# A change to a kernel

A Trainium2 kernel in raw Bass. Each change is traced through the code before it is run; then its result is given, and at the end why.

## The inputs

From the reference program:

~~~python
D_MODEL = 1024
BATCH = 1
SEQ = 512
DEPTH = 1
DEC_BATCH = 1
DEC_SEQ = 32
PAST_LEN = 512
CHUNK = 64
GLA_HEADS = 4
GLA_DV = D_MODEL // 2 // GLA_HEADS
GLA_DK = GLA_DV // 2
GLA_GATE_RANK = 16
GLA_TAU = 16.0
GLA_WIDTH = GLA_HEADS * GLA_DV
SWA_HEAD_DIM = 64
SWA_Q_HEADS = D_MODEL // 2 // SWA_HEAD_DIM
SWA_KV_HEADS = 2
SWA_GROUP = SWA_Q_HEADS // SWA_KV_HEADS
SWA_WIDTH = SWA_Q_HEADS * SWA_HEAD_DIM
WINDOW = 128
WINDOW_CHUNKS = WINDOW // CHUNK
MIX_WIDTH = GLA_WIDTH + SWA_WIDTH
N_GROUPS = 4
EXPERTS_PER_GROUP = 8
EXPERT_FF = 256
TOP_K_INNER = 2
DEEPNORM_ALPHA = (2.0 * DEPTH) ** 0.25
DEEPNORM_BETA = (8.0 * DEPTH) ** -0.25
LN_EPS = 1e-5
NEG_INF = -1e30
IN_SPLITS = (GLA_HEADS * GLA_DK, GLA_HEADS * GLA_DK, GLA_WIDTH, GLA_WIDTH, GLA_GATE_RANK,
             SWA_WIDTH, SWA_KV_HEADS * SWA_HEAD_DIM, SWA_KV_HEADS * SWA_HEAD_DIM)
IN_WIDTH = sum(IN_SPLITS)
kernel_name = "hymba_gla_swa_sink_hmoe_deepnorm_adaln_stream_step"
~~~

The reference program's inputs, by name, type and shape:

~~~text
x_prompt: float32 [1, 512, 1024]
x_sample: float32 [1, 32, 1024]
c_prompt: float32 [1, 1024]
c_sample: float32 [1, 1024]
state_gla: float32 [1, 1, 4, 64, 128]
cache_swa_k: float32 [1, 1, 128, 2, 64]
cache_swa_v: float32 [1, 1, 128, 2, 64]
ada_w: float32 [1, 1024, 6144]
ada_b: float32 [1, 6144]
w_in: float32 [1, 1024, 2320]
gla_a2_w: float32 [1, 16, 256]
gla_a2_b: float32 [1, 256]
gla_norm_w: float32 [1, 128]
swa_sinks: float32 [1, 8]
w_o: float32 [1, 1024, 1024]
ln1_g: float32 [1, 1024]
ln1_b: float32 [1, 1024]
router_g_w: float32 [1, 1024, 4]
router_g_b: float32 [1, 4]
router_e_w: float32 [1, 4, 1024, 8]
router_e_b: float32 [1, 4, 8]
moe_w_gate: float32 [1, 4, 8, 1024, 256]
moe_w_up: float32 [1, 4, 8, 1024, 256]
moe_w_down: float32 [1, 4, 8, 256, 1024]
ln2_g: float32 [1, 1024]
ln2_b: float32 [1, 1024]
~~~

## The kernel

This version passes the check below. Parts that the changes do not touch are left out, as marked.

~~~python
import concourse.bass as bass
from concourse import mybir
from contextlib import ExitStack
def hymba_stream_step(nc, x_prompt, x_sample, c_prompt, c_sample, state_gla, cache_swa_k, cache_swa_v,
                      ada_w, ada_b, w_in, gla_a2_w, gla_a2_b, gla_norm_w, swa_sinks, w_o, ln1_g, ln1_b,
                      router_g_w, router_g_b, router_e_w, router_e_b, moe_w_gate, moe_w_up, moe_w_down,
                      ln2_g, ln2_b,
                      y_prompt, y_sample, state_prompt, k_prompt, v_prompt, state_sample, k_sample, v_sample):
    f32, i32, bf16 = mybir.dt.float32, mybir.dt.int32, mybir.dt.bfloat16
    f32r = mybir.dt.float32r
    ALU = mybir.AluOpType
    ACT = mybir.ActivationFunctionType
    AX = mybir.AxisListType
    P = 128
    D = x_prompt.shape[2]
    KD = D // P
    LP, LS = x_prompt.shape[1], x_sample.shape[1]
    T = LP + LS
    NP = LP // P
    NT = NP + 1
    ROWS = [P] * NP + [LS]
    CH = 64
    NCH = LP // CH
# ... lines 24 to 29 left out
    E = NG * NE
# ... lines 31 to 39 left out
    UC = 256
    C = 64
    PAIRS = 2 * T
    NOV = PAIRS // (C + 1)
    OVT = (T - 1) // C
    NBLK = E + NOV
    EMPTY = 4096
    KSTEP = 1024
    R = 5
# ... lines 49 to 55 stand in the diff
    NR1 = NR - 1
    units = []
    NA1 = 2 * D // UC
    NA = 6 * D // UC
# ... lines 60 to 78 left out
    number = {u: n for n, u in enumerate(units)}
    ctx = ExitStack()
    with ctx:
        def sb(name, shape, dt=f32):
            return ctx.enter_context(nc.sbuf_tensor(name, shape, dt))
        def sem(name):
            return ctx.enter_context(nc.semaphore(name))
        bank = [ctx.enter_context(nc.psum_tensor(f"bank{i}", [P, 512], f32)) for i in range(8)]
# ... lines 87 to 90 left out
        ring = sb("ring", [P, NR, KD * UC])
        hH = place_r("h_high", [P, KD, T])
        x_tok = sb("x_tok", [P, NT, D])
        biasH = sb("biasH", [P, NQ, KW])
        ln2 = biasH[:, :, :].rearrange("p h n -> p (h n)").rearrange("p (a n) -> p a n", a=2)
        skT = sb("skT", [P, LP + WIN + LS])
        gaT = sb("gaT", [RANK, T])
# ... lines 98 to 100 left out
        S = sb("S", [P, NCH + 3, 2, DV])
# ... lines 102 to 120 left out
        block_hot = svt[:, :, :].rearrange("p j n -> p (j n)")[:, 0:2 * NT * NBLK].rearrange("p (i n) -> p i n", i=2 * NT)
        ident = sb("ident", [P, P])
        tri = sb("tri", [P, P])
        tup = sb("tup", [P, P])
        before = sb("before", [P, P])
        ones = sb("ones", [P, P])
        dist = sb("dist", [P, KW])
        epst = sb("epst", [P, 1])
        iow = sb("iow", [P, 40])
        iof = sb("iof", [P, C])
        thr = sb("thr", [P, OVT])
# ... lines 132 to 137 stand in the diff
        stat = sb("stat", [P, 2, 16])
        lg = sb("lg", [P, NT, NG + E])
# ... lines 140 to 145 stand in the diff
        ent = sb("ent", [P, NBLK])
        wts = sb("wts", [P, 2, NT])
        tokv = sb("tokv", [P, 2, NT])
        srci = sb("srci", [P, NBLK], i32)
        dsti = sb("dsti", [P, NBLK], i32)
        wsl = modrt[:, 2 * D - 2 * NBLK:2 * D].rearrange("p (a b) -> p a b", a=2)
# ... lines 152 to 155 left out
        hL = place_r("h_low", [P, KD, T])
        areaA = early_sb("areaA", [P, KD, T])
        hT, mixT = areaA, areaA
        areaB = early_sb("areaB", [P, 8 * T * 2])
        GW = 2 * T
# ... lines 161 to 170 left out
        gt2w = areaA[:, :, :].rearrange("p k t -> p (k t)")[:, 4 * T:4 * T + KD * UC]
        gt2_tiles = [[ring[:, NR - 1, :], gt2w], [ring[:, FREE, :], gt2w]]
# ... lines 173 to 180 left out
        LATE = (R - 2) * 3 * KD * UC - (KD * T + 8 * GW)
# ... lines 182 to 191 left out
        xg = sb("xg", [P, 2, HALF])
        xT = sb("xT", [P, 2, 4, P])
        ye = sb("ye", [P, 2, HALF])
        rows_late = S[:, :, :, :].rearrange("p n a v -> p (n a v)")
        gtw = rows_late[:, 0:2 * HALF].rearrange("p (b n) -> p b n", b=2)
        yt = rows_late[:, 2 * HALF:3 * HALF]
        modS = [rows_late[:, 3 * HALF:3 * HALF + D], modrt[:, 0:D], modrt[:, D:2 * D]]
# ... lines 199 to 205 left out
        dv = sem("dve_chain")
        ac = sem("act_chain")
        pl = sem("pool_chain")
# ... lines 209 to 221 left out
        s_mod, s_modb, s_ln1, s_ln2, s_kc = sem("mod_stored"), sem("mod_rows"), sem("ln1_rows"), sem("ln2_rows"), sem("cache_loaded")
# ... lines 223 to 226 left out
        r_ex0, r_ex, oh_ready, pe_rank, extra_ready, pe_start, hot_ready, pe_tbl, tbl_ready, ov_ready = (sem(n) for n in (
# ... lines 228 to 230 left out
        s_sc = [sem("rows_scattered0"), sem("rows_scattered1")]
        pe_xe, xe_ev, sg_done, hid_done, pe_hT, hT_ev, y_ev2 = (sem(n) for n in (
            "xe_transposed", "xe_evacuated", "silu_done", "hid_done", "hid_transposed", "hidT_evacuated", "ye_evacuated"))
        w_gu = [sem(f"gate_up_loaded{k}") for k in range(R)]
        w_dn = [sem(f"down_loaded{k}") for k in range(R)]
        pe_gu = [sem(f"gate_up_done{k}") for k in range(R)]
# ... lines 237 to 242 stand in the diff
        s_out, s_kv = sem("outputs_stored"), sem("caches_stored")
        at_zero = sem("A_zeroed")
        gates = sem("output_gates")
        gt2_ev = sem("gt2_evacuated")
# ... lines 247 to 252 left out
        def tok(j):
            return slice(P * j, P * j + ROWS[j])
        SUM_BANKS = [(0, 1), (2, 3), (4, 7), (5, 6), (0, 1)]
# ... lines 256 to 261 left out
        def slot(n):
            return ring[:, place(n), :]
        def ada_half(u):
            return cols(ada_w[0, u % 2 * HALF:(u % 2 + 1) * HALF], u // 2 * 2 * UC, 2 * UC)
        def unit_src(kind, u):
# ... lines 267 to 278 left out
            if kind in ("gv0", "gv1", "gr0", "gr1"):
                h = int(kind[-1])
                return [(None, cols(w_in[0, h * HALF:(h + 1) * HALF], O_GV if kind[1] == "v" else O_GR, 2 * UC))]
# ... lines 282 to 291 left out
        def wslot(k):
            if k < 2:
                return ring[:, 3 * k:3 * k + 3, :].rearrange("p r n -> p (r n)")
# ... lines 295 to 334 left out
        def _(sp):
            sp.dma_start(crow[0:KD, :], c_prompt[0, :].rearrange("(k p) -> k p", p=P)).then_inc(s_c, 16)
            sp.dma_start(crow[KD:2 * KD, :], c_sample[0, :].rearrange("(k p) -> k p", p=P)).then_inc(s_c, 16)
            sp.dma_start(adab[:, :], ada_b[0, :].rearrange("(u n) -> u n", n=UC)).then_inc(s_adab, 16)
            for n, (kind, u) in enumerate(units):
                if n == 2:
                    sp.dma_start(x_tok[:, 0:NP, :], x_prompt[0].rearrange("(j p) n -> p j n", p=P)).then_inc(s_x, 16)
                    sp.dma_start(x_tok[0:LS, NP, :], x_sample[0]).then_inc(s_x, 16)
                if n == number[("wo", 0)]:
                    sp.wait_ge(pe_tok, len(TOK))
                    for b in range(2):
                        sp.dma_start(gt2_tiles[0][b].rearrange("p (k n) -> p k n", k=KD // 2), ada_half(NA2 + b)).then_inc(s_gtw[0], 16)
                    sp.dma_start(x_tok[:, 0:NP, :], x_prompt[0].rearrange("(j p) n -> p j n", p=P)).then_inc(s_x, 16)
                    sp.dma_start(x_tok[0:LS, NP, :], x_sample[0]).then_inc(s_x, 16)
                if n == number[("gr0", 0)]:
                    sp.dma_start(rw[:, :, 0:NG], cols(router_g_w[0], 0, NG)).then_inc(s_misc2, 16)
                    for g in range(NG):
                        sp.dma_start(rw[:, :, NG + g * NE:NG + (g + 1) * NE], cols(router_e_w[0, g], 0, NE)).then_inc(s_misc2, 16)
                    sp.dma_start(rb[:, 0:NG], router_g_b.to_broadcast([P, NG])).then_inc(s_misc2, 16)
                    sp.dma_start(rb[:, NG:NG + E], router_e_b.rearrange("o g e -> o (g e)").to_broadcast([P, E])).then_inc(s_misc2, 16)
                if former(n) is not None:
                    sp.wait_ge(*freed(former(n)))
                for g, src in unit_src(kind, u):
# ... lines 358 to 366 left out
                    sp.dma_start(dst, src).then_inc(full[place(n)], 16)
            def load(e, k, r):
                dst = piece(k, r).rearrange("p (h k n) -> p h k n", h=2, k=4) if r < 2 else piece(k, r).rearrange("p (f n) -> p f n", f=NF)
                sp.dma_start(dst, expert_src(e, r)).then_inc(w_gu[k] if r < 2 else w_dn[k], 16)
            sp.wait_ge(*freed(former(N0)))
            sp.dma_start(gt2_tiles[1][0].rearrange("p (k n) -> p k n", k=KD // 2), ada_half(NA2 + 2)).then_inc(s_gtw[1], 16)
            sp.wait_ge(pe_mod, NPAIR2 + 1)
            sp.dma_start(gt2_tiles[1][1].rearrange("p (k n) -> p k n", k=KD // 2), ada_half(NA2 + 3)).then_inc(s_gtw[1], 16)
            for e, r in ORDER:
                k, n = e % R, e // R
                if e < 2:
                    p = 3 * e + r
                    if p in SPARE:
                        sp.wait_ge(pe_mod, SPARE[p])
                    else:
                        sp.wait_ge(*freed([m for m in range(N0) if PLACE[m] == p][-1]))
                elif e < R:
                    if r == 0:
                        sp.wait_ge(*((pe_y, NT), (h2_ready, NP), (x_norm, NT))[e - 2])
                elif r < 2:
                    sp.wait_ge(pe_gu[k], n)
                else:
                    sp.wait_ge(pe_dn[k], n)
                load(e, k, r)
            sp.wait_ge(ov_ready, 1)
            pairs = sp.value_load(ovi[0:1, 0:1], min_val=0, max_val=NOV // 2)
            with ExitStack() as taken:
                for i in range(NOV // 2):
                    taken.enter_context(sp.If(pairs > i))
                    for b in (E + 2 * i, E + 2 * i + 1):
                        k = b % R
                        e = sp.value_load(ovi[0:1, b - E + 1:b - E + 2], min_val=0, max_val=E - 1)
                        sp.wait_ge(pe_gu[k], b // R)
                        load(e, k, 0)
                        load(e, k, 1)
                        sp.wait_ge(pe_dn[k], b // R)
# ... lines 403 to 418 stand in the diff
            def link(ins):
                chain[0] += 1
                ins.then_inc(pl, 1)
                pool.wait_ge(pl, chain[0])
            link(pool.memset(epst[:, :], EPS))
            link(pool.memset(ident[:, :], 0.0))
            link(pool.affine_select(out=ident[:, :], in_=ident[:, :], compare_op=ALU.not_equal, fill=1.0, base=0,
# ... lines 426 to 428 left out
            link(pool.affine_select(out=tri[:, :], in_=tri[:, :], compare_op=ALU.is_ge, fill=0.0, base=0,
                                    pattern=[[1, P]], channel_multiplier=-1))
            link(pool.memset(tri[0:CH, CH:P], 0.0))
            link(pool.memset(tup[:, :], 1.0))
            link(pool.affine_select(out=tup[:, :], in_=tup[:, :], compare_op=ALU.is_ge, fill=0.0, base=-1,
                                    pattern=[[-1, P]], channel_multiplier=1))
            link(pool.memset(tup[CH:P, 0:CH], 0.0))
            link(pool.memset(before[:, :], 1.0))
            link(pool.affine_select(out=before[:, :], in_=before[:, :], compare_op=ALU.is_ge, fill=0.0, base=-1,
# ... lines 438 to 441 left out
            for t in range(4):
                link(pool.tensor_copy(sel[:, 2 * t:2 * t + 2], ident[:, 32 * t:32 * t + 2]))
# ... lines 444 to 448 left out
            for k in range(2):
                link(pool.iota(tokv[:, k, :], pattern=[[P, NT]], base=k * KSTEP - EMPTY, channel_multiplier=1,
                          allow_small_or_imprecise_dtypes=True))
            link(pool.iota(iof[:, :], pattern=[[1, C]], base=0, channel_multiplier=0, allow_small_or_imprecise_dtypes=True))
            link(pool.iota(thr[:, :], pattern=[[C, OVT]], base=C, channel_multiplier=0, allow_small_or_imprecise_dtypes=True))
            link(pool.memset(halfc[0:C, :], float(2 * EMPTY)))
# ... lines 455 to 460 stand in the diff
            for dst, old, new in ((k_sample, kc[LS:P, :], skt[0:LS, 1, :]), (v_sample, svt[LS:P, NP, :], svt[0:LS, NP + 1, :])):
                d = dst[0, 0].rearrange("t h d -> t (h d)")
                pool.dma_start(d[0:WIN - LS, :], old).then_inc(s_kv, 16)
                pool.dma_start(d[WIN - LS:WIN, :], new).then_inc(s_kv, 16)
# ... lines 465 to 467 left out
            pool.dma_start(ln2[:, 0, :], ln2_g.to_broadcast([P, D])).then_inc(s_ln2, 16)
            pool.dma_start(ln2[:, 1, :], ln2_b.to_broadcast([P, D])).then_inc(s_ln2, 16)
# ... lines 470 to 473 left out
            def prompt_rows(a, loaded):
                c = slice((a + 2) * D, (a + 3) * D)
                pool.dma_start(modP[a], mod_d[0:1, c].to_broadcast([P, D])).then_inc(loaded, 16)
            def sample_rows(a):
                c = slice((a + 2) * D, (a + 3) * D)
                pool.dma_start(modS[a][0:LS, :], mod_d[1:2, c].to_broadcast([LS, D])).then_inc(s_mods, 16)
# ... lines 480 to 506 left out
            for b in range(2):
                for h in range(2):
                    c = 5 * D + h * HALF
                    pool.dma_start(gtw[h * C:(h + 1) * C, b, :], mod_d[b:b + 1, c:c + HALF].to_broadcast([C, HALF])).then_inc(s_gt2, 16)
            pool.wait_ge(tbl_ready, 1)
            def gather(b, a):
                pool.indirect_dma_start(
                    out=xg[:, a, :], out_offset=None, in_=h2_d[:, :],
                    in_offset=bass.IndirectOffsetOnAxis(ap=srci[:, b:b + 1], axis=0),
                    bounds_check=2 * T - 1, oob_is_err=False).then_inc(s_g[a], 16)
            def scatter(b, a):
                pool.wait_ge(y_ev2, b + 1)
# ... lines 519 to 525 stand in the diff
            pairs = pool.value_load(ovi[0:1, 0:1], min_val=0, max_val=NOV // 2)
            for e in range(E + 2):
                if e < E:
                    pool.wait_ge(pe_xe, e + 1)
# ... lines 530 to 532 left out
            with ExitStack() as taken:
                for i in range(NOV // 2):
                    taken.enter_context(pool.If(pairs > i))
                    for b in (E + 2 * i, E + 2 * i + 1):
                        if b + 2 < NBLK:
                            pool.wait_ge(pe_xe, b + 1)
                            gather(b + 2, b % 2)
                    for b in (E + 2 * i, E + 2 * i + 1):
# ... lines 541 to 546 stand in the diff
            def link(ins):
                chain[0] += 1
                ins.then_inc(ac, 1)
                act.wait_ge(ac, chain[0])
            act.wait_ge(pl, NCONST)
            act.wait_ge(pe_c, 1)
            act.activation(cx[:, :], bank[0][:, 0:2 * KD], ACT.Exp, scale=-1.0).then_inc(c_ex, 1)
# ... lines 554 to 568 left out
            def evac_t(tb):
# ... lines 570 to 575 left out
                act.activation(d[0:m, 0:c], bank[1 + tb % 2][0:m, 0:c], ACT.Copy, scale=s).then_inc(t_ev, 1)
                act.activation(d[0:m, off:off + T - c], bank[5 + tb % 2][0:m, 0:T - c], ACT.Copy, scale=s).then_inc(t_ev, 1)
            act.wait_ge(s_misc, 16 * 7)
            act.activation(wga_r[:, 0, :, :], wga[:, :, :], ACT.Copy).then_inc(ga_high, 1)
            for k in range(KD):
                act.wait_ge(sc_ready, k // 4 + 1)
                act.wait_ge(xt_ev, 2 * NT)
                act.activation(hH[:, k, 0:LP], hT[:, k, 0:LP], ACT.Identity, scale=scale_of(k, 0), bias=shift_of(k, 0))
                act.activation(hH[:, k, LP:T], hT[:, k, LP:T], ACT.Identity, scale=scale_of(k, 1), bias=shift_of(k, 1)).then_inc(h_high, 1)
# ... lines 585 to 598 left out
            link(act.activation(zt, zt, ACT.Exp, scale=-1.0))
            act.activation(zt, zt, ACT.Ln, bias=1.0).then_inc(z_ln, 1)
# ... lines 601 to 607 left out
            act.activation(ebn, bc, ACT.Exp, scale=-1.0).then_inc(e_ready, 1)
# ... lines 609 to 614 left out
            act.activation(skT[:, LP:LP + WIN], bank[1][:, 0:WIN], ACT.Copy).then_inc(t_ev, 1)
# ... lines 616 to 627 left out
            def evac_pt(j):
                r = ROWS[j]
                nb = 1 if j == 0 else 2
                for f in range(4):
# ... lines 632 to 637 left out
                    else:
                        link(act.activation(PT[:, 2 * f:2 * f + 2, 0, 0:r], src[:, :, 0, :], ACT.Copy))
                        act.activation(PT[0:LS, 2 * f:2 * f + 2, 1, 0:r], src[0:LS, :, 1, :], ACT.Copy).then_inc(pt_ev, 1)
# ... lines 641 to 662 left out
            def mix_stats(j):
# ... lines 664 to 676 left out
                act.activation(ss, ss, ACT.Sqrt, scale=1.0 / DV, bias=epst[0:r, 0:1]).then_inc(o_sq, 1)
# ... lines 678 to 686 left out
            def rstd(j):
                act.wait_ge(v_ready, j + 1)
                v = stat[0:ROWS[j], j % 2, 13:14]
                act.activation(v, v, ACT.Sqrt, bias=epst[0:ROWS[j], 0:1]).then_inc(v_ln, 1)
# ... lines 691 to 703 left out
            def scale_x(j):
                r = ROWS[j]
                x = x_tok[0:r, j, :]
                act.wait_ge(x_norm, j + 1)
                act.activation(x, x, ACT.Copy, scale=ALPHA).then_inc(x_al, 1)
# ... lines 709 to 719 left out
            link(act.activation(rt[:, 0, 0:NT * NG], rt[:, 0, 0:NT * NG], ACT.Exp))
# ... lines 721 to 739 left out
            with ExitStack() as taken:
                for i in range(NOV // 2):
                    taken.enter_context(act.If(pairs > i))
                    for b in (E + 2 * i, E + 2 * i + 1):
# ... lines 744 to 753 stand in the diff
            pe.wait_ge(s_c, 32)
            pe.transpose(bank[0][:, 0:2 * KD], crow[:, :], ident[0:2 * KD, 0:2 * KD]).then_inc(pe_c, 1)
            pe.wait_ge(cs_ready, 1)
            pe.wait_ge(s_adab, 16)
# ... lines 758 to 760 left out
            def ada(p, bk):
# ... lines 762 to 768 left out
                for t in range(4):
                    u, c = 2 * p + t // 2, slice(t % 2 * P, t % 2 * P + P)
                    pe.matmul(bank[bk][32 * t:32 * t + 2, 0:P], ident[0:NA, u:u + 1].to_broadcast([NA, 2]), adab[:, c],
# ... lines 772 to 781 left out
            for q in range(2 * NT):
# ... lines 783 to 786 left out
                for k in range(4):
                    kk = 4 * half + k
                    mm = pe.transpose(bank[1 + q % 2][:, k * r:(k + 1) * r], x_tok[0:r, j, kk * P:(kk + 1) * P], ident[0:r, 0:r])
# ... lines 790 to 803 left out
            def proj_t(tb, w, cs):
# ... lines 805 to 807 left out
                for bk, ts in ((1, slice(0, t_cut(tb))), (5, slice(t_cut(tb), T))):
# ... lines 809 to 821 left out
            proj_t(0, (wga_r[:, 0, :, :], wga_r[:, 1, :, :]), slice(0, RANK)).then_inc(pe_t, 1)
            tb = 1
            for q, kind in enumerate(("gq", "gk")):
                pe.wait_ge(iw_l, q + 1)
                for b in range(2):
                    proj_t(tb, unit_parts(q), slice(b * P, (b + 1) * P)).then_inc(pe_t, 1)
# ... lines 828 to 843 left out
            for q in (2, 3):
                pe.wait_ge(iw_l, q + 1)
                for b in range(2):
                    proj_t(tb, unit_parts(q), slice(b * P, (b + 1) * P)).then_inc(pe_t, 1)
                    tb += 1
            pe.wait_ge(iw_l, 5)
            proj_t(tb, unit_parts(4), slice(0, 2 * HD)).then_inc(pe_t, 1)
            pe.wait_ge(s_kc, 16)
            pe.wait_ge(t_ev, 18)
            pe.transpose(bank[1][:, 0:WIN], kc[:, :], ident[:, :]).then_inc(pe_t, 1)
# ... lines 854 to 1076 left out
            pe.wait_ge(pl, NSLOT)
# ... lines 1078 to 1104 left out
            def turn_x(a, gw, free):
# ... lines 1106 to 1108 left out
                for k in range(4):
                    mm = pe.transpose(bank[a][:, k * P:(k + 1) * P],
                                      xg[:, a, :].rearrange("p (n k) -> p k n", k=4)[:, k, :], ident[:, :])
# ... lines 1112 to 1125 left out
            def turn_h(a, ready, free):
# ... lines 1127 to 1129 left out
                pe.transpose(bank[4][:, 0:P], hid[:, a, :], ident[:, :]).then_inc(pe_hT, 1)
            def down(a, k, loaded, turned, free):
# ... lines 1132 to 1136 left out
                for f in range(NF):
                    for c in range(2):
                        mm = pe.matmul(bank[5 + a][c * C:(c + 1) * C, :], hT2[:, a, f * C:(f + 1) * C],
                                       w[:, f, c * HALF:(c + 1) * HALF], start=(f == 0), stop=(f == NF - 1))
                mm.then_inc(pe_dn[k], 1)
            pe.wait_ge(tbl_ready, 1)
# ... lines 1143 to 1159 left out
            with ExitStack() as taken:
                for i in range(NOV // 2):
                    taken.enter_context(pe.If(pairs > i))
                    for b in (E + 2 * i, E + 2 * i + 1):
                        gate_up(b % 2, b % R, 32 * (b // R + 1), b + 1, b - 1)
                    for b in (E + 2 * i, E + 2 * i + 1):
                        turn_h(b % 2, b + 1, b)
                        if b + 2 < NBLK:
# ... lines 1168 to 1194 stand in the diff
            def link(ins):
                chain[0] += 1
                ins.then_inc(dv, 1)
                dve.wait_ge(dv, chain[0])
            def bcast(ap, shape):
                return ap.broadcast_to(shape)
            dve.wait_ge(pl, NCONST)
            link(dve.scalar_tensor_tensor(dist[:, :], dist[:, :], -1.0, dist[:, :], ALU.mult, ALU.max))
            link(dve.memset(dist[0:CH, WIN + CH:KW], 1e32))
            link(dve.memset(dist[CH:P, 0:CH], 1e32))
# ... lines 1205 to 1207 left out
            link(dve.tensor_scalar(cx[:, :], cx[:, :], 1.0, None, ALU.add))
# ... lines 1209 to 1215 left out
            for i in range(2):
# ... lines 1217 to 1220 left out
                dve.tensor_scalar(shsc[:, 2 * KD + KD * i:2 * KD + KD * (i + 1)], bank[0][:, 48 + 8 * i:56 + 8 * i], 1.0, None,
                                  ALU.add).then_inc(sc_ready, 1)
                dve.wait_ge(sc_ready, i + 1)
                if i == 0:
                    dve.wait_ge(ga_high, 1)
                    dve.tensor_tensor(wga_r[:, 1, :, :], wga[:, :, :], wga_r[:, 0, :, :].bitcast(f32), ALU.subtract).then_inc(h_low, 1)
                dve.wait_ge(xt_ev, 2 * NT)
                for k in range(4 * i, 4 * i + 4):
                    dve.wait_ge(h_high, k + 1)
                    for b, cs in ((0, slice(0, LP)), (1, slice(LP, T))):
                        dve.tensor_scalar(hT[:, k, cs], hT[:, k, cs], scale_of(k, b), shift_of(k, b), ALU.mult, ALU.add).then_inc(h_ready, 1)
                    dve.wait_ge(h_ready, 2 * (k + 1))
                    dve.tensor_tensor(hL[:, k, :], hT[:, k, :], hH[:, k, :].bitcast(f32), ALU.subtract).then_inc(h_low, 1)
            def low_unit(q):
                dve.wait_ge(iw_h, q + 1)
                tile = HIGH[q][0] if q in HIGH else q % 2
                dve.tensor_tensor(ring_r[:, place(NA1 + q), :], slot(NA1 + q), wH[tile].bitcast(f32), ALU.subtract).then_inc(iw_l, 1)
# ... lines 1238 to 1240 left out
            for j in range(NT):
                r = ROWS[j]
                dve.wait_ge(pe_z, j + 1)
                dve.tensor_tensor(z[0:r, j, :], bank[7 if j % 2 == 0 else 0][0:r, 0:H * DK], a2b[0:r, :], ALU.add).then_inc(z_ev, 1)
# ... lines 1245 to 1248 left out
            dve.scalar_tensor_tensor(z, z, 0.0, zt, ALU.min, ALU.subtract).then_inc(l_ready, 1)
# ... lines 1250 to 1255 left out
            for a in range(2):
                bp = bc[:, a, 0:LP].rearrange("p (n t) -> p n t", t=CH)
                link(dve.tensor_tensor(ed[:, a, 0:LP].rearrange("p (n t) -> p n t", t=CH),
                                       bcast(bp[:, :, CH - 1:CH], [P, NCH, CH]), bp, ALU.subtract))
                dve.tensor_tensor(ed[:, a, LP:T], bcast(bc[:, a, T - 1:T], [P, LS]), bc[:, a, LP:T], ALU.subtract).then_inc(b_ready, 1)
# ... lines 1261 to 1294 left out
            def scores(j, g):
# ... lines 1296 to 1301 left out
                for par in range(2):
                    dve.wait_ge(pe_qk, 4 * j + 2 * g + par + 1)
                    h0 = 4 * par + 2 * g
                    dve.scalar_tensor_tensor(sc[0:r, h0:h0 + 2, 0:n],
                                             bank[1 + par][0:r, :].rearrange("p (a n) -> p a n", a=2)[:, :, 0:n],
                                             HD ** -0.5, biasH[0:r, h0:h0 + 2, w0:w1], ALU.mult, ALU.add).then_inc(s_ev, 1)
# ... lines 1308 to 1396 left out
            def ln_stats(x, j, done):
                r = ROWS[j]
                st = stat[0:r, j % 2, :]
                link(dve.bn_stats(st[:, 0:6], x[:, 0:512]))
                link(dve.bn_stats(st[:, 6:12], x[:, 512:D]))
                dve.bn_aggr(st[:, 12:14], st[:, 0:12]).then_inc(done, 1)
            def logits(j):
                r = ROWS[j]
                dve.wait_ge(pe_rt, j + 1)
                dve.tensor_tensor(lg[0:r, j, :], bank[7][0:r, 0:NG + E], rb[0:r, :], ALU.add).then_inc(rt_ev, 1)
# ... lines 1407 to 1427 left out
            def modulated(j):
# ... lines 1429 to 1431 left out
                st = stat[0:r, j % 2, :]
# ... lines 1433 to 1446 left out
                dve.tensor_tensor(h2[0:r, j % 2, :], h2[0:r, j % 2, :], md[1][0:r, :], ALU.add).then_inc(h2_ready, 1)
# ... lines 1448 to 1453 left out
            def x_shift(j):
                x = x_tok[0:ROWS[j], j, :]
                dve.tensor_tensor(x, x, ln1[0:ROWS[j], 1, :], ALU.add).then_inc(x_norm, 1)
# ... lines 1457 to 1479 left out
            link(dve.tensor_tensor(q4(0), g, over(0, R4), ALU.subtract))
            first_max(g, 0, q4(1), q4(2), NG, R4)
            link(dve.tensor_scalar(q4(2), q4(2), 1e30, -1e30, ALU.mult, ALU.add))
            link(dve.tensor_tensor(ex.rearrange("p j (g e) -> p j g e", g=NG), ex.rearrange("p j (g e) -> p j g e", g=NG),
                                   bcast(q4(2).unsqueeze(3), [P, NT, NG, NE]), ALU.add))
            link(dve.tensor_reduce(rs[:, 3, :], ex, AX.X, ALU.max))
            first_max(ex, 3, q5(6), q5(4), E, R5)
            link(dve.scalar_tensor_tensor(q5(6), q5(4), -2e30, ex, ALU.mult, ALU.add))
            link(dve.tensor_reduce(rs[:, 4, :], q5(6), AX.X, ALU.max))
            first_max(q5(6), 4, q5(7), q5(5), E, R5)
            dve.tensor_tensor(picks[:, :, :], q5(4), q5(5), ALU.add).then_inc(oh_ready, 1)
            dve.tensor_tensor(rs[:, 5, :], rs[:, 4, :], rs[:, 3, :], ALU.subtract).then_inc(r_ex0, 1)
            dve.wait_ge(pl, NSLOT)
            I2 = 2 * NT
            hots = rt[:, 4:6, :].rearrange("p i (j e) -> p (i j) e", j=NT)
            held = rt[:, 6:8, :].rearrange("p i (j e) -> p (i j) e", j=NT)
            held3 = rt[:, 8:10, :].rearrange("p i (j e) -> p (i j) e", j=NT)
# ... lines 1497 to 1503 left out
            link(dve.tensor_reduce(pick(0), held, AX.X, ALU.add))
            dve.wait_ge(pe_rank, 1)
            link(dve.tensor_tensor(rt[0:E, 9, 0:OVT], bcast(bank[1][0:E, 0:1], [E, OVT]), thr[0:E, :], ALU.is_gt))
            dve.tensor_reduce(extra[:, :], rt[0:E, 9, 0:OVT], AX.X, ALU.add).then_inc(extra_ready, 1)
            ranks = bcast(bank[0][:, 0:NT * E].unsqueeze(1), [P, 2, NT * E])
            link(dve.tensor_tensor(rt[:, 6:8, :], rt[:, 4:6, :], ranks, ALU.mult))
            link(dve.tensor_reduce(pick(1), held, AX.X, ALU.add))
            steps = rt[:, 6, 0:I2 * OVT].rearrange("p (i m) -> p i m", i=I2)
            link(dve.tensor_tensor(steps, wide(1, OVT), tile_over(thr[:, :], OVT), ALU.is_ge))
            link(dve.tensor_reduce(pick(2), steps, AX.X, ALU.add))
            link(dve.scalar_tensor_tensor(pick(3), pick(2), -float(C), pick(1), ALU.mult, ALU.add))
# ... lines 1515 to 1517 left out
            link(dve.tensor_reduce(pick(4), held3, AX.X, ALU.add))
            link(dve.scalar_tensor_tensor(pick(4), pick(4), float(E - 1), pick(2), ALU.add, ALU.add))
            link(dve.tensor_tensor(pick(4), pick(4), pick(0), ALU.subtract))
            link(dve.scalar_tensor_tensor(pick(4), pick(2), 1.0, pick(4), ALU.is_ge, ALU.mult))
            link(dve.tensor_tensor(pick(4), pick(4), pick(0), ALU.add))
            link(dve.tensor_tensor(block01, tile_over(iof[:, 0:NBLK], NBLK), wide(4, NBLK), ALU.is_equal))
            dve.tensor_tensor(block_hot, block01, bcast(tokv[:, :, :].rearrange("p k j -> p (k j)").unsqueeze(2), [P, I2, NBLK]),
                              ALU.mult).then_inc(hot_ready, 1)
            dve.wait_ge(r_ex, 1)
            link(dve.tensor_reduce(rs[:, 1, :], q4(0), AX.X, ALU.add))
            link(dve.tensor_scalar(rs[:, 2, :], rs[:, 5, :], 1.0, None, ALU.add))
# ... lines 1529 to 1531 left out
            dve.tensor_tensor(weight_hot, block01, bcast(wts[:, :, :].rearrange("p k j -> p (k j)").unsqueeze(2), [P, I2, NBLK]),
                              ALU.mult).then_inc(hotw_ready, 1)
            x_shift(NP - 1)
            dve.wait_ge(pe_tbl, 1)
# ... lines 1536 to 1542 stand in the diff
            for kind in range(2):
                dve.tensor_copy(wsl[:, kind, :], bank[5 + kind][:, 0:NBLK]).then_inc(wsl_ready, 1)
            dve.wait_ge(tbl_ready, 1)
            first = rt[0:1, 6:10, :].rearrange("p i n -> p (i n)")[:, 0:NOV * E].rearrange("p (b e) -> p b e", b=NOV)
            link(dve.tensor_tensor(first, bcast(bank[2][0:1, 1:E + 1].unsqueeze(1), [1, NOV, E]),
                                   bcast(iof[0:1, 0:NOV].unsqueeze(2), [1, NOV, E]), ALU.is_le))
            link(dve.tensor_reduce(ent[0:1, 1:NOV + 1], first, AX.X, ALU.add))
            link(dve.tensor_scalar(ent[0:1, 1:NOV + 1], ent[0:1, 1:NOV + 1], float(E - 1), None, ALU.min))
            link(dve.tensor_scalar(rt[0:1, 6, 0:NOV // 2], bcast(bank[2][0:1, E:E + 1], [1, NOV // 2]), 1.0, 0.5, ALU.mult, ALU.mult))
            link(dve.tensor_tensor(rt[0:1, 6, 0:NOV // 2], rt[0:1, 6, 0:NOV // 2], iof[0:1, 0:NOV // 2], ALU.is_gt))
            link(dve.tensor_reduce(ent[0:1, 0:1], rt[0:1, 6, 0:NOV // 2], AX.X, ALU.add))
            dve.tensor_copy(ovi[0:1, 0:NOV + 1], ent[0:1, 0:NOV + 1]).then_inc(ov_ready, 1)
# ... lines 1555 to 1564 left out
            def gated_rows(b, free):
                a = b % 2
                dve.wait_ge(pe_dn[b % R], b // R + 1)
                if free is not None:
                    dve.wait_ge(s_sc[a], free)
# ... lines 1570 to 1575 left out
                dve.tensor_tensor(ye[:, a, :], ye[:, a, :], yt[:, :], ALU.add).then_inc(y_ev2, 1)
# ... lines 1577 to 1593 left out
            with ExitStack() as taken:
                for i in range(NOV // 2):
                    taken.enter_context(dve.If(pairs > i))
                    for b in (E + 2 * i, E + 2 * i + 1):
                        hidden(b % 2, b + 1, b - 1)
                    for b in (E + 2 * i + 2, E + 2 * i + 3):
                        if b < NBLK:
                            evac_x(b % 2, b + 1, gate_up_done(b - 2))
# ... lines 1602 to 1631 stand in the diff
        "ln2_g", "ln2_b"]
_OUTS = [(1, 512, 1024), (1, 32, 1024), (1, 1, 4, 64, 128), (1, 1, 128, 2, 64), (1, 1, 128, 2, 64),
         (1, 1, 4, 64, 128), (1, 1, 128, 2, 64), (1, 1, 128, 2, 64)]
def kernel(**inputs):
# ... lines 1636 to 1641 left out
    for name in _INS:
        a = _np.ascontiguousarray(inputs[name])
        arrays[f"in_{name}_dram"] = a
        args.append(nc.dram_tensor(f"in_{name}_dram", a.shape, _mybir.dt.from_np(a.dtype), kind="ExternalInput").ap())
    for i, shape in enumerate(_OUTS):
        args.append(nc.dram_tensor(f"out_{i}_dram", shape, _mybir.dt.float32, kind="ExternalOutput").ap())
# ... lines 1648 to 1650 left out
~~~

## The check

Each version is built for the chip and then run in the instruction-level simulator with its race detector on. The run must end, and the outputs must be finite and agree with the reference within bounds. A version can fail by a data race, a semaphore race, a deadlock, NaN or inf, wrong values, a read of memory that it has not written, or a refusal by the build. The simulator fills memory that was never written with NaN and refuses most reads of bytes that still belong to an earlier tile.

## Change 1, to the kernel above

~~~diff
--- before.py
+++ after.py
@@ -49,7 +49,9 @@
     HALF = D // 2
     mod_d = nc.dram_tensor("mod_scratch", [2, 6 * D], f32).ap()
     h2_d = nc.dram_tensor("h2_scratch", [2 * T, HALF], f32).ap()
-    yb_d = nc.dram_tensor("expert_rows", [4 * KSTEP, HALF], f32).ap()
+    YROWS = 2 * (2 * LP + 2 * LS)
+    yb_d = nc.dram_tensor("expert_rows", [YROWS, HALF], f32).ap()
+    FINAL = [T // P] + list(range(T // P))
     def cols(w, c, n):
         return w[:, c:c + n].rearrange("(k p) n -> p k n", p=P)
     NR = 6
@@ -132,6 +134,8 @@
         halfc = sb("halfc", [P, 1])
         before_b = sb("before_b", [P, P], bf16)
         ones_b = sb("ones_b", [P, P], bf16)
+        twice = sb("twice", [P, CH])
+        twice_s = sb("twice_s", [2 * LS, LS])
         picks = sb("picks", [P, NT, E], bf16)
         extra = sb("extra", [E, 1])
         small = sb("small", [P, 80])
@@ -140,6 +144,7 @@
         rt = modrt[:, 0:10 * NT * E].rearrange("p (i n) -> p i n", i=10)
         block01 = rt[:, 6:9, :].rearrange("p i n -> p (i n)").rearrange("p (i n) -> p i n", i=2 * NT)
         second_row = rt[:, 9, 0:NBLK]
+        behind = rt[:, 9, NBLK:2 * NBLK]
         weight_hot = rt[:, 0:3, :].rearrange("p i n -> p (i n)").rearrange("p (i n) -> p i n", i=2 * NT)
         rs = sb("rs", [P, 12, NT])
         pk = sb("pk", [P, 6, 2 * NT])
@@ -237,6 +242,7 @@
         pe_dn = [sem(f"down_done{k}") for k in range(R)]
         s_fin = [sem(f"final_rows{j}") for j in range(NT)]
         f_v, f_l, f_o = sem("final_var"), sem("final_rstd"), sem("final_out")
+        f_z, f_g, r_chain, f_last = sem("final_scaled"), sem("final_times_g"), sem("final_rstd_chain"), sem("last_tile_out")
         y_part = sem("ye_parts")
         x_al, pe_sum, x_norm = sem("x_scaled"), sem("sums_done"), sem("x_normed")
         hotw_ready, pe_wtb, wsl_ready = sem("weight_onehots"), sem("weight_table_done"), sem("slot_weights")
@@ -403,16 +409,19 @@
                         load(e, k, 2)
             for a in range(2):
                 sp.wait_ge(s_sc[a], pairs * 16 + 16 * (E // 2))
-            rows2 = yb_d.rearrange("(k t h) n -> t k (h n)", k=2, h=2)
-            for j in range(NT):
-                sp.dma_start(ring[0:ROWS[j], j, :].rearrange("p (k n) -> p k n", k=2),
-                             rows2[P * j:P * j + ROWS[j], :, :]).then_inc(s_fin[j], 16)
-            for j in range(NT):
-                sp.wait_ge(f_o, j + 1)
+            rows2 = yb_d.rearrange("(r h) n -> r (h n)", h=2)
+            for j in FINAL:
+                if j < NP:
+                    sp.dma_start(ring[:, j, :].rearrange("p (u n) -> p u n", u=2),
+                                 rows2[2 * P * j:2 * P * (j + 1), :].rearrange("(u p) n -> p u n", u=2)).then_inc(s_fin[j], 16)
+                else:
+                    sp.dma_start(ring[0:2 * LS, j, 0:D], rows2[2 * LP:2 * LP + 2 * LS, :]).then_inc(s_fin[j], 16)
+            for q, j in enumerate(FINAL):
+                sp.wait_ge(*((f_o, q + 1) if q < NT - 1 else (f_last, 1)))
                 dst = y_prompt[0, P * j:P * (j + 1), :] if j < NP else y_sample[0]
                 sp.dma_start(dst, x_tok[0:ROWS[j], j, :]).then_inc(s_out, 16)
             sp.wait_ge(s_out, 16 * NT)
-        NCONST, NSLOT = 24, 30
+        NCONST, NSLOT, NPAIRS = 24, 30, 32
         @block.gpsimd
         def _(pool):
             chain = [0]
@@ -455,6 +464,8 @@
             link(pool.memset(halfc[C:P, :], float(2 * EMPTY + 1)))
             link(pool.tensor_copy(before_b[:, :], before[:, :]))
             link(pool.memset(ones_b[:, :], 1.0))
+            link(pool.tensor_tensor(twice[:, :], ident[:, 0:CH], ident[:, CH:P], ALU.add))
+            link(pool.tensor_tensor(twice_s[:, :], ident[0:2 * LS, 0:LS], ident[0:2 * LS, LS:2 * LS], ALU.add))
             pool.wait_ge(tok_ev, NT)
             pool.dma_start(k_prompt[0, 0].rearrange("t h d -> t (h d)"), skt[:, 0, :]).then_inc(s_kv, 16)
             pool.dma_start(v_prompt[0, 0].rearrange("t h d -> t (h d)"), svt[:, NP - 1, :]).then_inc(s_kv, 16)
@@ -519,7 +530,7 @@
                 pool.indirect_dma_start(
                     out=yb_d[:, :], out_offset=bass.IndirectOffsetOnAxis(ap=dsti[:, b:b + 1], axis=0),
                     in_=ye[:, a, :], in_offset=None,
-                    bounds_check=4 * KSTEP - 1, oob_is_err=False).then_inc(s_sc[a], 16)
+                    bounds_check=YROWS - 1, oob_is_err=False).then_inc(s_sc[a], 16)
             gather(0, 0)
             gather(1, 1)
             pool.wait_ge(ov_ready, 1)
@@ -541,6 +552,11 @@
                         scatter(b, b % 2)
             for a in range(2):
                 pool.wait_ge(s_g[a], 16 * (E // 2) + 16)
+            pool.wait_ge(s_ln2, 32)
+            for q, j in enumerate(FINAL[:-1]):
+                x = x_tok[0:ROWS[j], j, :]
+                pool.wait_ge(f_g, q + 1)
+                pool.tensor_tensor(x, x, ln2[0:ROWS[j], 1, :], ALU.add).then_inc(f_o, 1)
         @block.scalar
         def _(act):
             chain = [0]
@@ -744,10 +760,17 @@
                         silu(b % 2, None, (pe_gu[b % R], b // R + 1))
                     for b in (E + 2 * i, E + 2 * i + 1):
                         evac_hT(b % 2, b + 1)
-            for j in range(NT):
-                v = stat[0:ROWS[j], j % 2, 13:14]
-                act.wait_ge(f_v, j + 1)
-                act.activation(v, v, ACT.Sqrt).then_inc(f_l, 1)
+            for q, j in enumerate(FINAL):
+                r = ROWS[j]
+                st = stat[0:r, q % 2, :]
+                act.wait_ge(f_v, q + 1)
+                act.activation(st[:, 13:14], st[:, 13:14], ACT.Sqrt).then_inc(f_l, 1)
+                act.wait_ge(f_l, q + 1)
+                act.activation(st[:, 14:15], st[:, 14:15], ACT.Identity, scale=st[:, 13:14]).then_inc(r_chain, 1)
+                act.wait_ge(r_chain, q + 1)
+                for half in range(2):
+                    act.activation(x_tok[0:r, j, half * 512:(half + 1) * 512], bank[SUM_BANKS[q][half]][0:r, :], ACT.Identity,
+                                   scale=st[:, 13:14], bias=st[:, 14:15]).then_inc(f_z, 1)
         @block.tensor
         def _(pe):
             pe.wait_ge(pl, NCONST)
@@ -1168,27 +1191,39 @@
                             turn_x(b % 2, 16 * ((b + 2) // 2 + 1), b + 1)
                         down(b % 2, b % R, 16 * (b // R + 1), b + 1, b - 1)
                     pe.wait_ge(xe_ev, min(E + 2 * i + 4, NBLK))
-            def sum_out(j):
-                return [bank[i][0:ROWS[j], :] for i in SUM_BANKS[j]]
-            def sum_x(j):
-                r = ROWS[j]
-                for half, out in enumerate(sum_out(j)):
-                    pe.matmul(out, ident[0:r, 0:r], x_tok[0:r, j, half * 512:(half + 1) * 512], start=True, stop=False)
+            def sum_x(q):
+                j = FINAL[q]
+                for half in range(2):
+                    out, c = bank[SUM_BANKS[q][half]], slice(half * 512, (half + 1) * 512)
+                    if j < NP:
+                        for u in range(2):
+                            pe.matmul(out[u * CH:(u + 1) * CH, :], ident[:, u * CH:(u + 1) * CH], x_tok[:, j, c], start=True, stop=False)
+                    else:
+                        pe.matmul(out[0:LS, :], ident[0:LS, 0:LS], x_tok[0:LS, j, c], start=True, stop=False)
+            def sum_rows(q):
+                j = FINAL[q]
+                pe.wait_ge(s_fin[j], 16)
+                for half in range(2):
+                    out = bank[SUM_BANKS[q][half]]
+                    if j < NP:
+                        for u in range(2):
+                            c = u * D + half * 512
+                            mm = pe.matmul(out[u * CH:(u + 1) * CH, :], twice[:, :], ring[:, j, c:c + 512], start=False, stop=True)
+                    else:
+                        mm = pe.matmul(out[0:LS, :], twice_s[:, :], ring[0:2 * LS, j, half * 512:(half + 1) * 512], start=False, stop=True)
+                mm.then_inc(pe_sum, 1)
             pe.wait_ge(x_al, NT)
-            for j in range(3):
-                sum_x(j)
-            for j in range(NT):
-                r = ROWS[j]
-                pe.wait_ge(s_fin[j], 16)
-                if j >= 3:
-                    if j == 4:
-                        pe.wait_ge(f_o, 1)
-                    sum_x(j)
-                for k in range(2):
-                    for half, out in enumerate(sum_out(j)):
-                        c = k * D + half * 512
-                        mm = pe.matmul(out, ident[0:r, 0:r], ring[0:r, j, c:c + 512], start=False, stop=(k == 1))
-                mm.then_inc(pe_sum, 1)
+            pe.wait_ge(pl, NPAIRS)
+            for q in range(3):
+                sum_x(q)
+            for q in range(NT):
+                if q == 3:
+                    pe.wait_ge(s_fin[FINAL[q]], 16)
+                    sum_x(q)
+                if q == 4:
+                    pe.wait_ge(f_z, 2)
+                    sum_x(q)
+                sum_rows(q)
         @block.vector
         def _(dve):
             chain = [0]
@@ -1536,7 +1571,11 @@
             link(dve.tensor_scalar(ent[:, :], bank[7][:, 0:NBLK], 2.0, halfc[:, 0:1], ALU.mult, ALU.add))
             link(dve.tensor_scalar(second_row, ent[:, :], 2.0 * KSTEP, -2.0 * KSTEP, ALU.is_ge, ALU.mult))
             dve.tensor_tensor(srci[:, :], ent[:, :], second_row, ALU.add).then_inc(tbl_ready, 1)
-            link(dve.tensor_copy(dsti[:, :], ent[:, :]))
+            link(dve.tensor_scalar(dsti[:, :], srci[:, :], -2 * CH, None, ALU.bitwise_and))
+            link(dve.tensor_scalar(behind, srci[:, :], float(2 * LP), -2.0 * LS, ALU.is_ge, ALU.mult))
+            link(dve.scalar_tensor_tensor(behind, behind, 2.0 * CH, second_row, ALU.add, ALU.mult))
+            link(dve.scalar_tensor_tensor(behind, behind, -1.0 / (2 * KSTEP), srci[:, :], ALU.mult, ALU.add))
+            link(dve.tensor_tensor(dsti[:, :], behind, dsti[:, :], ALU.add))
             x_scale(NP)
             x_shift(NP)
             dve.wait_ge(pe_wtb, 1)
@@ -1602,30 +1641,29 @@
                     for b in (E + 2 * i, E + 2 * i + 1):
                         gated_rows(b, 16 * (b // 2))
             dve.wait_ge(s_ln2, 32)
-            def spread(j):
-                st = stat[0:ROWS[j], j % 2, :]
-                dve.wait_ge(pe_sum, j + 1)
-                link(dve.bn_stats(st[:, 0:6], bank[SUM_BANKS[j][0]][0:ROWS[j], :]))
-                link(dve.bn_stats(st[:, 6:12], bank[SUM_BANKS[j][1]][0:ROWS[j], :]))
+            def spread(q):
+                r = ROWS[FINAL[q]]
+                st = stat[0:r, q % 2, :]
+                dve.wait_ge(pe_sum, q + 1)
+                link(dve.bn_stats(st[:, 0:6], bank[SUM_BANKS[q][0]][0:r, :]))
+                link(dve.bn_stats(st[:, 6:12], bank[SUM_BANKS[q][1]][0:r, :]))
                 link(dve.bn_aggr(st[:, 12:14], st[:, 0:12]))
+                link(dve.tensor_scalar(st[:, 14:15], st[:, 12:13], -1.0, None, ALU.mult))
                 link(dve.tensor_scalar(st[:, 13:14], st[:, 13:14], EPS, None, ALU.add))
                 dve.reciprocal(st[:, 13:14], st[:, 13:14]).then_inc(f_v, 1)
-            def normalised(j):
+            def times_g(q):
+                j = FINAL[q]
                 x = x_tok[0:ROWS[j], j, :]
-                st = stat[0:ROWS[j], j % 2, :]
-                for half in range(2):
-                    c = slice(half * 512, (half + 1) * 512)
-                    link(dve.scalar_tensor_tensor(x[:, c], bank[SUM_BANKS[j][half]][0:ROWS[j], :], st[:, 12:13], ln2[0:ROWS[j], 0, c],
-                                                  ALU.subtract, ALU.mult))
-                dve.wait_ge(f_l, j + 1)
-                dve.scalar_tensor_tensor(x, x, st[:, 13:14], ln2[0:ROWS[j], 1, :], ALU.mult, ALU.add).then_inc(f_o, 1)
-            for j in range(NT + 1):
-                if j < NT:
-                    if j >= 2:
-                        dve.wait_ge(f_o, j - 1)
-                    spread(j)
-                if j >= 1:
-                    normalised(j - 1)
+                dve.wait_ge(f_z, 2 * (q + 1))
+                dve.tensor_tensor(x, x, ln2[0:ROWS[j], 0, :], ALU.mult).then_inc(f_g, 1)
+                if q == NT - 1:
+                    dve.wait_ge(f_g, NT)
+                    dve.tensor_tensor(x, x, ln2[0:ROWS[j], 1, :], ALU.add).then_inc(f_last, 1)
+            for q in range(NT + 1):
+                if q < NT:
+                    spread(q)
+                if q >= 1:
+                    times_g(q - 1)
 _INS = ["x_prompt", "x_sample", "c_prompt", "c_sample", "state_gla", "cache_swa_k", "cache_swa_v",
         "ada_w", "ada_b", "w_in", "gla_a2_w", "gla_a2_b", "gla_norm_w", "swa_sinks", "w_o", "ln1_g", "ln1_b",
         "router_g_w", "router_g_b", "router_e_w", "router_e_b", "moe_w_gate", "moe_w_up", "moe_w_down",
~~~

### Trace

**1. Hunks in order.**
- `expert_rows` shrinks to `YROWS` rows, and `FINAL` reorders the final tiles.
- New tiles `twice` and `twice_s`.
- New alias `behind` in `rt` row 9.
- New semaphores `f_z`, `f_g`, `r_chain`, `f_last`.
- SP loads `ring` in a new row layout and stores in `FINAL` order. `NPAIRS` = 32.
- Pool builds `twice` and `twice_s`.
- The scatter bound becomes `YROWS - 1`.
- Pool takes the final addition of the ln2 bias.
- ACT forms -mean*rstd and writes normalised rows from PSUM to `x_tok`.
- PE sums pair rows through `twice`.
- DVE computes `dsti` by five operations from `srci`.
- DVE ends with `spread` and `times_g`.

**2. Sizes.** T = 544 and NT = 5. `YROWS` = 2*(1024+64) = 2176. `FINAL` = [4, 0, 1, 2, 3]. NOV = 1088//65 = 16, so NBLK = 48. NT*E = 160, so `behind` covers columns 48 to 95 of a 160-column row and does not meet `second_row`. `rt` ends at element 1600, while `wsl` starts at 2048-96 = 1952. The new tiles add 256 + 128 = 384 bytes per partition, which is small growth.

**3. Is the index arithmetic right?** With m = 2t+h, `ent` = m + 2048k for a filled slot and 8192+h for an empty one. `srci` = m when filled and 6144+h when empty.
- Prompt: m & -128 is 128b. `behind` goes 0, then 128*(-2048k), then m + 128k. The sum is 256b + 128k + (m mod 128).
- Sample, m from 1024 to 1087: `behind` becomes -64, then 64*(-2048k), then m + 64k. The sum is 2048 + 64k + (m-1024), at most 2175.
- Empty: 6144+h, plus 64, plus 6144 = 12352+h, above the bound of 2175, so it is dropped.

Every value is a small exact integer in fp32. The and runs int32 to int32 with an integer immediate, which raw-bit mode takes as a pattern.

**4. Do the loads match?** `rows2` pairs the halves, so paired row 128b + 64k + i belongs to token 64b+i. For j = 0, u = 1 reads rows 128 to 255, block b = 1, with k = 0 on partitions 0-63 and k = 1 on 64-127. `twice` has ones at p = c and p = 64+c, so it adds both. The sample part takes rows 1024 to 1087, and `twice_s` adds partitions c and 32+c. The shapes are [128,64] by [128,512] and [64,32] by [64,512]. The ring slot holds 2048 elements, which equals 2*D. The layout agrees.

**5. How are the `dsti` operations ordered on DVE?** The lines in sequence are:
`dve.tensor_tensor(srci[:, :], ent[:, :], second_row, ALU.add).then_inc(tbl_ready, 1)`
`link(dve.tensor_scalar(dsti[:, :], srci[:, :], -2 * CH, None, ALU.bitwise_and))`
The first writes `srci` and increments `tbl_ready`, not `dv`. `link` places its wait after its own instruction, so nothing stands between the two. DVE's `dve.wait_ge(tbl_ready, 1)` comes only after both `wsl` copies. Before the change the next instruction read `ent`, whose writer was linked, so no wait was needed there. Now it reads `srci` straight after the write.

**6. Could the queue itself order them?** The Trainium skill's page "VectorE: DVE Perf Modes" states that the DRAIN does not make a same-engine read-after-write safe, and that a semaphore or one intervening DVE operation is what removed the stale read. Neither is present for the bitwise_and. The other printed same-engine reads wait, as in `dve.wait_ge(h_ready, 2 * (k + 1))` before `hT` is read. The `behind` operation also reads `srci`. It follows the link's wait on `dv`, but that wait names the and's completion. The unordered pair is the write of `srci` and the first read of it, all 128 partitions by 48 columns.

**7. Constants and Pool.** The two new additions are links 31 and 32, and PE waits `pl` for 32 before using `twice`. `ident` is complete through earlier links. Pool's final addition reads only SBUF. `pool.wait_ge(s_ln2, 32)` covers `ln2`, and `f_g` >= q+1 covers the product.

**8. Final statistics.** `stat` has 16 columns, so column 14 fits. At q = 2, `spread(2)` reuses stat slot 0 after `times_g(0)` waited for `f_z` >= 2, and all of ACT's reads of that slot for q = 0 come before those increments. On ACT, `f_l` orders the Sqrt before the product and `r_chain` orders the product before use. The result is rstd*x - mean*rstd, as required.

**9. PSUM.** For q = 4, banks 0 and 1 return. PE waits `f_z` >= 2, which covers ACT's reads, and DVE's `bn_stats` reads came before `f_v`, which ACT awaited. Each prompt half writes two quadrants, 0-63 or 64-127, so its start flag clears only its own bits. ACT's write of `x_tok` follows `pe_sum` through `f_v`, after PE has read it.

**10. Last tile and stores.** DVE waits `f_g` >= 5 before reading its own product, then raises `f_last`. SP awaits `f_o` 1 to 4 and then `f_last`. The `f_o` increments come from Pool alone, in queue order. No circular wait appears.

**11. Weighing.** The arithmetic, layout, banks and final pipeline hold. The one gap is the bitwise_and reading `srci` with no wait after its writer. It is present on every schedule and is met before the scatters that use `dsti`. If the stale bytes were consumed they would give wrong destinations, but the detector should report the unordered pair first. The forecast is a data race on `srci`.

Verdict before the run: it fails with a data race (chance of passing: 6 in 100).

### Result

The version failed with a data race.

~~~text
RaceCondition: Single-core race (core 0)
READ(srci) without proper synchronization with prior op WRITE(srci) which is DVE instruction #366, but this READ is only synchronized with DVE instructions through #365.
Prior Instruction I-6604 : DVE TensorTensor wait:S[dve_chain]>=166 out=[dt.int32@srci_set:[[48, 128], [1, 48]]] in=[dt.float32@ent_set:[[48, 128], [1, 48]], dt.float32@modrt_set+1440:[[2048, 128], [1, 48]]] op=AluOpType.add  update:S[table_ready]++1
Current Instruction I-6605 : DVE TensorScalarPtr out=[dt.int32@dsti_set:[[48, 128], [1, 48]]] in=[dt.int32@srci_set:[[48, 128], [1, 48]], -128] op0=AluOpType.bitwise_and reverse0=False op1=AluOpType.bypass reverse1=False apply_transpose=False is_tensor_scalar_addr=False is_scalar_tensor_tensor=False is_tensor_tensor_scan=False negate_second_output=False  update:S[dve_chain]++1
~~~

## Trying a fix

Step 5 found this fault. Current Instruction I-6605 is the bitwise_and reading `srci`; Prior Instruction I-6604, DVE #366, writes it and raises only `table_ready`, while the read is covered through #365. A DVE wait on `tbl_ready` before the read supplies the missing order.

~~~diff
--- before.py
+++ after.py
@@ -1572,4 +1572,5 @@
             link(dve.tensor_scalar(second_row, ent[:, :], 2.0 * KSTEP, -2.0 * KSTEP, ALU.is_ge, ALU.mult))
             dve.tensor_tensor(srci[:, :], ent[:, :], second_row, ALU.add).then_inc(tbl_ready, 1)
+            dve.wait_ge(tbl_ready, 1)
             link(dve.tensor_scalar(dsti[:, :], srci[:, :], -2 * CH, None, ALU.bitwise_and))
             link(dve.tensor_scalar(behind, srci[:, :], float(2 * LP), -2.0 * LS, ALU.is_ge, ALU.mult))
~~~

The write of `srci` is what raises `tbl_ready` to 1, so the wait orders both later reads of `srci` behind it. The count of `dv` stays as it was, no memory is added, and no cycle arises because the increment precedes the wait in the DVE queue. The remaining risk is a second fault in the new final stage, such as a race on `x_tok` or `stat`, which this stop could have hidden; its printed handoffs recount cleanly. Chance of passing: 87 in 100.

The patched version passed the check.

The pass confirms that the wait closes the race and that no second fault lay behind it in the simulator; the patched version was not run on a chip. The forecast's "both later reads of `srci`" is wrong: three later DVE operations read it. The patch cures the fault and keeps the whole change. It gives up only the overlap of the two neighbours, and the later DVE wait on `tbl_ready` is redundant.

## Why change 1 failed

The Trainium skill's page "VectorE: DVE Perf Modes" gives the rule: the DRAIN does not make a same-engine read-after-write safe. The tail of a tile just written was measured stale on trn2, so a chip is exposed, and stale `srci` would give wrong scatter rows; that harm was not run for this kernel. Before the change the next line, `link(dve.tensor_copy(dsti[:, :], ent[:, :]))`, read `ent`, whose writer was linked.

The trace in hindsight. Steps 5 and 6 decided it, and they hold: one found the missing wait, the other tied it to the engine's rule. The pass with the one added wait settles, for the simulator, what steps 3, 4 and 7 to 10 closed by reading: index arithmetic, row layout, Pool constants, statistics, banks and stores. No run tested these hunks singly. The space judgement in step 2 rested on small growth, since much of the allocation is left out; both versions were built.

To carry over. When a changed Vector instruction takes a new input, find that input's last writer and the wait or explicit drain that covers it: for instance a wait on the semaphore that this writer raises, for a compute writer one on the completion of a later compute instruction of the same engine, or one on an increment of another engine that had itself waited for the writer. A chain helper that waits after its own instruction does not order that instruction's reads behind a preceding writer that signals a different semaphore.
